# A change to a kernel

A Trainium2 kernel in Tile. Each change is traced through the code before it is run; then its result is given, and at the end why.

## The inputs

From the reference program:

~~~python
D_MODEL = 2048
BATCH = 1
SEQ = 256
DEPTH = 2
N_MIXERS = 2
N_A = (DEPTH + 1) // 2
N_B = DEPTH // 2
S5_WIDTH = D_MODEL
S5_GROUP = 16
S5_GROUPS = S5_WIDTH // S5_GROUP
S5_STATE = 64
S5_DT_MIN = 1e-3
S5_DT_MAX = 1e-1
LRU_WIDTH = ((4 * D_MODEL // 3 + 255) // 256) * 256
LRU_BLOCKS = 16
LRU_BLOCK = LRU_WIDTH // LRU_BLOCKS
LRU_C = 8.0
CONV_WIDTH = 4
FFN_HIDDEN = ((8 * D_MODEL // 3 + 255) // 256) * 256
N_MOD = 6
EPS = 1e-6
kernel_name = "adaln_hybrid_s5_rglru_swiglu"
~~~

The reference program's inputs, by name, type and shape:

~~~text
x: float32 [1, 256, 2048]
c: float32 [1, 2048]
norm_g: float32 [2, 2, 2048]
w_ada: float32 [2, 2048, 12288]
b_ada: float32 [2, 12288]
s5_w_in: float32 [1, 2048, 2048]
s5_lam_re: float32 [1, 128, 64]
s5_lam_im: float32 [1, 128, 64]
s5_log_dt: float32 [1, 128]
s5_b_re: float32 [1, 128, 64, 16]
s5_b_im: float32 [1, 128, 64, 16]
s5_c_re: float32 [1, 128, 16, 64]
s5_c_im: float32 [1, 128, 16, 64]
s5_d: float32 [1, 2048]
s5_w_glu: float32 [1, 2048, 4096]
lru_w_in: float32 [1, 2048, 5632]
lru_conv_w: float32 [1, 4, 1, 2816]
lru_conv_b: float32 [1, 2816]
lru_w_rg: float32 [1, 16, 176, 176]
lru_b_rg: float32 [1, 2816]
lru_w_ig: float32 [1, 16, 176, 176]
lru_b_ig: float32 [1, 2816]
lru_lam: float32 [1, 2816]
lru_w_out: float32 [1, 2816, 2048]
ffn_w_gu: float32 [2, 2048, 11264]
ffn_w_down: float32 [2, 5632, 2048]
final_g: float32 [2048]
~~~

## The kernel

This version passes the check below. Parts that the changes do not touch are left out, as marked.

~~~python
import math
from contextlib import ExitStack
import numpy as np
import concourse.bass as bass
import concourse.tile as tile
from concourse import mybir
from concourse._compat import with_exitstack
from concourse.masks import make_identity
F32 = mybir.dt.float32
F32R = mybir.dt.float32r
I32 = mybir.dt.int32
AF = mybir.ActivationFunctionType
ALU = mybir.AluOpType
ADD, SUB, MUL = ALU.add, ALU.subtract, ALU.mult
PSUM = bass.MemoryType.PSUM
P = 128
T = 256
MAGIC = 12582912.0
LOG2E = 1.4426950408889634
LN2_HI = 0.693359375
LN2_LO = -2.12194440e-4
TWO_PI_A = 6.28125
TWO_PI_B = 0.0019350051879882812
TWO_PI_C = 2.0 * math.pi - TWO_PI_A - TWO_PI_B
PI_LIM = 3.1415925
def bc(ap, axis, n):
    ap = ap.unsqueeze(axis)
    shape = list(ap.shape)
    shape[axis] = n
    return ap.to_broadcast(shape)
# ... lines 31 to 54 left out
class S5:
    def __init__(self, nc, const, gen, ps, lam, bcd, ident):
        self.nc, self.const, self.gen, self.ps = nc, const, gen, ps
        self.lam, self.bcd, self.ident = lam, bcd, ident
        self.work = None
        self.gt = {}
        self.bct = {}
    def load(self):
        self.lam_t = self.const.tile([P, 4, 64], F32, name="s5lam")
        self.nc.sync.dma_start(self.lam_t, self.lam)
    def load_bc(self, t):
        if t < 16:
            bct = self.gen.tile([P, 4, 4, 16], F32, tag="bct", bufs=2, name=f"bct{t}")
            self.nc.sync.dma_start(bct, self.bcd[t])
            self.bct[t] = bct
    def prep(self, w):
        nc, c = self.nc, self.const
        v, s = nc.vector, nc.scalar
        N = 64
        lr, li, ldt, self.dsk = (self.lam_t[:, i] for i in range(4))
        self.ag = c.tile([P, 2, N, 4], F32, name="s5ag")
        self.al = c.tile([P, 3, N, 5], F32, name="s5al")
        self.dec = c.tile([P, N], F32, name="s5dec")
        self.ph = c.tile([P, 2, 2, N, 8], F32, name="s5ph")
        self.gs = c.tile([P, 2, 4, 4, 32], F32, name="s5gs")
        self.ls = [c.tile([P, 2, 4, 5, 32], F32, name=f"s5ls{i}") for i in range(4)]
        self.d0 = [c.tile([P, 4, 64], F32, name=f"s5d0{i}") for i in range(2)]
        self.pT = self.ps.tile([P, 4, 4, 32], F32, tag="pt", bufs=1, name="s5pT")
# ... lines 83 to 87 left out
        def one(nm):
            return w.tile([P, N], F32, tag=nm, name=nm)
        def two(nm):
            return w.tile([P, 2, N], F32, tag=nm, name=nm)
        mm = w.tile([P, 2, N, 4], F32, name="prm")
        nn = w.tile([P, 2, N, 4], F32, name="prn")
# ... lines 94 to 97 left out
            def wide(x):
                if not k:
                    return bc(x, 1, 2)
                return bc(x, 2, k)
# ... lines 102 to 110 left out
        def normalise(a):
            m = mm[:, :, :, 0]
            v.tensor_tensor(m, a, a, MUL)
            v.tensor_tensor(m[:, 0], m[:, 0], m[:, 1], ADD)
            v.tensor_scalar(m[:, 0], m[:, 0], -0.5, 1.5, MUL, ADD)
            v.tensor_tensor(a, a, bc(m[:, 0], 1, 2), MUL)
# ... lines 117 to 195 left out
    def gen_gl(self, t):
        if t >= 16:
            return
        nc, g = self.nc, self.gen
        e = nc.gpsimd
        bct = self.bct.pop(t)
        sl = slice(4 * t, 4 * t + 4)
        B = [bct[:, i] for i in range(2)]
        C = [bct[:, 2 + i] for i in range(2)]
        m = [g.tile([P, 4, 5, 16], F32, tag=f"gm{i}", bufs=1, name=f"gm{i}_{t}") for i in range(2)]
        def prod(out, a, pw, n):
            e.tensor_tensor(out[:, :, 0:n], bc(a, 2, n), bc(pw, 3, 16), MUL)
        agr, agi = self.ag[:, 0, sl], self.ag[:, 1, sl]
        alr, ali, aln = (self.al[:, i, sl] for i in range(3))
        for (x, pr, pi, dst, n, op1, pi2, op2) in (
                (C, alr, ali, self.ls[t % 4], 5, SUB, aln, SUB),
                (B, agr, agi, self.gs, 4, SUB, agi, ADD)):
            for ri, (u, w_, op) in enumerate(((pr, pi, op1), (pi2, pr, op2))):
                prod(m[0], x[0], u, n)
                prod(m[1], x[1], w_, n)
                for h in range(2):
                    pp = slice(64 * h, 64 * h + 64)
                    e.tensor_tensor(dst[pp, ri, :, :, 16 * h:16 * h + 16], m[0][pp, :, 0:n], m[1][pp, :, 0:n], op)
    def gen_p(self, t):
        if t >= 16:
            return
        nc, g = self.nc, self.gen
        sl = slice(4 * t, 4 * t + 4)
        pt = g.tile([P, 2, 4, 8, 8], F32, tag="pt", bufs=2, name=f"pt{t}")
        lo = [bc(self.ph[:, i, 0, sl], 2, 8) for i in range(2)]
        hi = [bc(self.ph[:, i, 1, sl], 3, 8) for i in range(2)]
        for i, e in ((0, nc.gpsimd), (1, nc.vector if self.work else nc.gpsimd)):
            if e is nc.gpsimd:
                pm = [g.tile([P, 4, 8, 8], F32, tag=f"pm{j}", bufs=1, name=f"pm{i}{j}_{t}") for j in range(2)]
            else:
                pm = self.work.tile([P, 2, 4, 8, 8], F32, tag="sm", bufs=1, name=f"pm{i}_{t}")
                pm = [pm[:, 0], pm[:, 1]]
            e.tensor_tensor(pm[0], lo[0], hi[i], MUL)
            e.tensor_tensor(pm[1], lo[1], hi[1 - i], MUL)
            e.tensor_tensor(pt[:, i], pm[0], pm[1], ADD if i else SUB)
        d0 = self.d0[t % 2]
        nc.scalar.activation(d0[:, :, 1:64], bc(self.dec[:, sl], 2, 63), AF.Copy)
        self.gt.setdefault(t, {}).update(pt=pt, d0=d0)
    def gen2(self, t):
        if t >= 16:
            return []
        nc, g = self.nc, self.gen
        gs, ls, pt = self.gs, self.ls[t % 4], self.pT
        d = self.gt.setdefault(t, {})
        def tr(i):
            if i == 0:
                d["G"] = g.tile([P, 2, 4, 128], F32, tag="G", bufs=2, name=f"G{t}")
            pg = self.ps.tile([P, 4, 128], F32, tag="pg", bufs=1, name=f"pg{t}_{i}")
            for r in range(4):
                nc.tensor.transpose(pg[:, r], gs[:, i, r], self.ident)
            nc.scalar.activation(d["G"][:, i], pg, AF.Copy)
        def tt(r, i):
            for q in range(4):
                nc.tensor.matmul(pt[32 * q:32 * q + 32, r, q:4], gs[:, i, r, 3], ls[:, i, r, 0:4 - q],
                                 start=(i == 0), stop=(i == 1), tile_position=(0, 32 * q), skip_group_check=True)
        def ev():
            d["T"] = g.tile([P, 4, 4, 32], F32, tag="T", bufs=3, name=f"T{t}")
            for r in range(4):
                nc.vector.scalar_tensor_tensor(d["T"][:, r], self.ident.rearrange("p (q c) -> p q c", c=32),
                                               self.dsk[:, 4 * t + r:4 * t + r + 1], pt[:, r], MUL, ADD)
        o = [lambda: tr(0)]
        o += [lambda r=r: (tt(r, 0), tt(r, 1)) for r in range(4)]
        return o + [lambda: (ev(), tr(1))]
    def u2(self, t, u):
        nc = self.nc
        U = self.work.tile([P, 4, 64], F32, tag="U2", bufs=2, name=f"U2_{t}")
        for r in range(4):
            for q in range(4):
                nc.scalar.activation(U[32 * q:32 * q + 32, r], u[32 * r:32 * r + 32, 64 * q:64 * q + 64], AF.Copy)
        self.gt[t]["U"] = U
    def states(self, t):
# ... lines 272 to 276 left out
        G, U = d["G"], d["U"]
        st = {}
        def mm(i, rr):
            if i == 0 and rr == 0:
                st["pv"] = self.ps.tile([P, 2, 4, 64], F32, tag="pv", bufs=1, name=f"pv{t}")
            for r in (rr, rr + 1):
                nc.tensor.matmul(st["pv"][:, i, r], G[:, i, r], U[:, r], start=True, stop=True)
        def chain():
# ... lines 285 to 287 left out
            def wt(nm):
                return w.tile([P, 2, T], F32, tag=nm, bufs=1, name=f"{nm}_{t}")
# ... lines 290 to 296 left out
            S = w.tile([P, 2, 4, 64], F32, tag="S", bufs=1, name=f"S_{t}")
# ... lines 298 to 304 left out
    def outs(self, t, done):
# ... lines 306 to 310 left out
        st = {}
        def rnd(q, j):
            U, S, Tt = d["U"], d["S"], d["T"]
            if q == 0 and j == 0:
                st["py"] = self.ps.tile([P, 4, 64], F32, tag="py", bufs=1, name=f"py{t}")
            py = st["py"]
            k = 32 * (q + 1)
            for r in range(4):
# ... lines 319 to 322 left out
                else:
                    nc.tensor.matmul(py[o, q, 1:64], ls[:, j - 1, r, q + 1], S[:, j - 1, r, 0:63],
                                     start=False, stop=(j == 2), tile_position=(0, 32 * r), skip_group_check=True)
        def fin():
            del self.gt[t]
            done(t, st["py"].rearrange("p a b -> p (a b)"))
        return [lambda q=q: (rnd(q, 0), rnd(q, 1), rnd(q, 2)) for q in range(4)] + [fin]
class Stream:
    def __init__(self, nc, raw, spl, items, nraw, npiece, cond, condz, ones, raw_mod):
        self.nc, self.raw, self.spl = nc, raw, spl
        self.items, self.nraw, self.npiece = items, nraw, npiece
        self.cond, self.condz, self.ones, self.mod = cond, condz, ones, raw_mod
        self.loaded = 0
        self.done = 0
        self.tiles = {}
        self.pieces = []
        self.live = 0
        self.part = 0
        self.ps = None
        self.ew = None
        self.bank = None
    def load(self, upto):
        while self.loaded < min(upto, len(self.items)):
            kind, ap, n = self.items[self.loaded]
            t = self.raw.tile([P, 2048], F32, tag="raw", name=f"raw{self.loaded}")
            nk = n if kind == "w" else 16
            self.nc.sync.dma_start(t[:, 0:nk * P], ap)
            self.tiles[self.loaded] = t
            self.loaded += 1
    def step(self):
        nc = self.nc
        i = self.done
        self.load(i + self.nraw)
        kind, _, n = self.items[i]
        t = self.tiles[i]
        if kind != "w":
            getattr(self, "ada_" + kind)(t, n)
            self.done += 1
            return
        h = (n + 1) // 2
        a, b = ((0, h), (h, n))[self.part]
        k = b - a
        wh = self.spl.tile([P, 8, P], F32R, tag="wh", name=f"wh{i}_{a}")
        wl = self.spl.tile([P, 8, P], F32R, tag="wl", name=f"wl{i}_{a}")
        src = t[:, a * P:b * P]
        dh = wh[:, 0:k].rearrange("p k m -> p (k m)")
        nc.scalar.activation(dh, src, AF.Copy)
        nc.vector.tensor_tensor(wl[:, 0:k].rearrange("p k m -> p (k m)"), src, dh.bitcast(F32), SUB)
        for j in range(k):
            self.pieces.append((wh[:, j], wl[:, j], j == k - 1))
        self.live += 1
        self.part += 1
        if self.part == 2:
            self.part = 0
            self.done += 1
    def ada_a(self, t, n):
        self.nc.vector.tensor_tensor_reduce(t, t, self.cond, 1.0, 0.0, MUL, ADD, self.mod[:, n:n + 1])
    def ada_g(self, t, n):
        self.nc.gpsimd.tensor_tensor(t, t, self.cond, MUL)
        self.nc.scalar.activation(t, t, AF.Copy, accum_out=self.mod[:, n:n + 1])
    def ada_p(self, t, n):
        nc = self.nc
        q = n % 4
        if q == 0:
            self.bank = self.ps.tile([P, 512], F32, tag="pa", bufs=1, name=f"pa{n}")
        for c in range(4):
            nc.tensor.matmul(self.bank[32 * c:32 * c + 32], self.condz[:, 4 * q + c], t[:, 512 * c:512 * c + 512],
                             start=(q == 0), stop=(q == 3), tile_position=(0, 32 * c), skip_group_check=True)
        if q == 3:
            rows = self.ew.tile([P, 512], F32, tag="par", bufs=1, name=f"par{n}")
            nc.scalar.activation(rows, self.bank, AF.Copy)
            pc = self.ps.tile([P, 4], F32, tag="pa", bufs=1, name=f"pc{n}")
            for j in range(4):
                nc.tensor.matmul(pc[:, j:j + 1], rows[:, j * P:j * P + P], self.ones[:, 0:1], start=True, stop=True)
            nc.vector.tensor_copy(self.mod[:, n - 3:n + 1], pc)
    def upto(self, n):
        while self.done < n:
            self.step()
    def ahead(self):
        while self.done < len(self.items) and (self.live < self.npiece or self.items[self.done][0] != "w"):
            self.step()
    def next(self):
        if not self.pieces:
            self.ahead()
        self.cur = self.pieces.pop(0)
        return self.cur[0], self.cur[1]
    def used(self):
        if self.cur[2]:
            self.live -= 1
            self.ahead()
    def take(self, n):
        while len(self.pieces) < n:
            self.step()
        out, self.pieces = self.pieces[:n], self.pieces[n:]
        return out
    def free(self, n):
        self.live -= n
        self.ahead()
class Model:
    def __init__(self, ctx, tc, d, out):
        self.ctx, self.tc, self.nc, self.d, self.out = ctx, tc, tc.nc, d, out
        self.side = []
    def pump(self, n=1):
        while self.side and n:
            try:
                next(self.side[0])
                n -= 1
            except StopIteration:
                self.side.pop(0)
    def mac(self, bank, w, x, first, last):
        mm = self.nc.tensor.matmul
        wh, wl = w
        if first:
            mm(bank, wh, x, start=True, stop=False, skip_group_check=True)
            mm(bank[:, 0], wl, x[:, 0], start=False, stop=False, skip_group_check=True)
        else:
            mm(bank[:, 0], wl, x[:, 0], start=False, stop=False, skip_group_check=True)
            mm(bank, wh, x, start=False, stop=last, skip_group_check=True)
    def product(self, ps, rhs, nk, name):
        bank = ps.tile([P, 2, T], F32, tag="mm", name=name)
        for k in range(nk):
            self.mac(bank, self.st.next(), rhs(k), k == 0, k == nk - 1)
            self.st.used()
        return bank
    def product2(self, ps, rhs, names):
        banks = [ps.tile([P, 2, T], F32, tag="mm", name=n) for n in names]
        w = self.st.take(32)
        for k in range(16):
            for i in range(2):
                self.mac(banks[i], w[16 * i + k][0:2], rhs(k), k == 0, k == 15)
            if k % 8 == 7:
                self.st.free(2)
        return banks
    def halves(self, pool, bank, dst, name):
        nc = self.nc
        lo = pool.tile([P, T], F32, tag="evlo", bufs=2, name=f"lo_{name}")
        nc.scalar.activation(lo, bank[:, 1], AF.Copy)
        nc.vector.tensor_tensor(dst, bank[:, 0], lo, ADD)
    def split(self, dst, src):
        self.nc.scalar.activation(dst[:, 0], src, AF.Copy)
        self.nc.vector.tensor_tensor(dst[:, 1], src, dst[:, 0].bitcast(F32), SUB)
    def mods(self, layer, which):
        b = layer * 96 + which * 16
        m = self.mod[:, b:b + 16]
        self.nc.vector.tensor_tensor(m, self.modr[:, b:b + 16], self.bada[:, b:b + 16], ADD)
        return m
    def scale(self, layer, which):
        sc = self.mods(layer, 3 * which + 1)
        self.sh = self.mods(layer, 3 * which)
        self.gsc = self.gscs[:, layer, which]
        self.nc.vector.scalar_tensor_tensor(self.gsc, sc, 1.0, self.ng[:, 2 * layer + which], ADD, MUL)
    def sq_add(self, k):
        nc = self.nc
        if k == 0:
            nc.scalar.activation(self.acc, self.X[:, k], AF.Square)
            return
        sq = self.sqp.tile([P, T], F32, tag="sq", bufs=2, name=f"sq{k}")
        nc.scalar.activation(sq, self.X[:, k], AF.Square)
        if k < 15:
            nc.vector.tensor_tensor(self.acc, self.acc, sq, ADD)
        self.sq = sq
    def rstd(self, ps, name):
        nc = self.nc
        bank = ps.tile([P, 2, T], F32, tag="nrm", bufs=1, name=f"nrm_{name}")
        pn = bank[:, 0, 0:2]
        for h in range(2):
            nc.tensor.matmul(pn[:, h:h + 1], self.acc[:, h * P:h * P + P], self.ones[:, 0:1], start=True, stop=False)
            nc.tensor.matmul(pn[:, h:h + 1], self.sq[:, h * P:h * P + P], self.ones[:, 0:1], start=False, stop=True)
        var = self.ew.tile([P, 2], F32, tag="var", bufs=1, name=f"var_{name}")
        rs = self.ew.tile([P, 2], F32, tag="rs", bufs=1, name=f"rs_{name}")
        nc.vector.tensor_scalar(var, pn, 1.0 / 2048.0, 1e-6, MUL, ADD)
        nc.gpsimd.tensor_tensor(rs, var, self.mhalf, ALU.pow)
        dg = self.ew.tile([P, 2, P], F32, tag="dgn", bufs=1, name=f"dgn_{name}")
        bank = ps.tile([P, 2, T], F32, tag="nrm", bufs=1, name=f"nrb_{name}")
        for h in range(2):
            nc.vector.tensor_scalar(dg[:, h], self.ident, rs[:, h:h + 1], None, MUL)
            nc.tensor.matmul(bank[:, 0, h * P:h * P + P], self.ones, dg[:, h], start=True, stop=True)
        return bank[:, 0]
    def modulate(self, ps, name):
        nc = self.nc
        ts = {}
        def scaled(k):
            ts[k] = self.ew.tile([P, T], F32, tag="nt1", bufs=4, name=f"nt{name}_{k}")
            nc.scalar.activation(ts[k], self.X[:, k], AF.Copy, scale=self.gsc[:, k:k + 1])
        for k in (1, 3, 5, 7):
            scaled(k)
        rs = self.rstd(ps, name)
        rsb = self.ew.tile([P, T], F32, tag="rsb", bufs=1, name=f"rsb_{name}")
        nc.scalar.activation(rsb, rs, AF.Copy)
        def norm(k):
            if k >= 16:
                return
            if k % 2:
                nc.gpsimd.tensor_tensor(ts[k], ts[k], rsb, MUL)
            else:
                ts[k] = self.ew.tile([P, T], F32, tag="nt0", bufs=2, name=f"nt{name}_{k}")
                nc.vector.scalar_tensor_tensor(ts[k], self.X[:, k], self.gsc[:, k:k + 1], rs, MUL, MUL)
            nc.scalar.activation(self.H[:, k, 0], ts[k], AF.Identity, bias=self.sh[:, k:k + 1])
        def low(k):
            nc.vector.scalar_tensor_tensor(self.H[:, k, 1], ts[k], self.sh[:, k:k + 1],
                                           self.H[:, k, 0].bitcast(F32), ADD, SUB)
        norm(0)
        norm(1)
        norm(2)
        for k in range(0, 16, 2):
            low(k)
            norm(k + 3)
            norm(k + 4)
            low(k + 1)
            if k + 9 < 16:
                scaled(k + 9)
    def rhs_h(self, k):
        return self.H[:, k]
    def ffn(self, layer, perm, nxt):
        nc, tc = self.nc, self.tc
        with ExitStack() as c:
            hp = c.enter_context(tc.tile_pool(name=f"ffn{layer}", bufs=1))
            ps = c.enter_context(tc.tile_pool(name=f"ffnps{layer}", bufs=4, space=PSUM))
            self.ew = hp
            self.modulate(ps, f"f{layer}")
            hid = hp.tile([P, 22, 2, T], F32R, name=f"hid{layer}")
            for half in range(2):
                for j in range(22):
                    nm = f"{layer}_{half}_{j}"
                    if j == 0 and half == 0:
                        bg, bu = self.product2(ps, self.rhs_h, [f"g{nm}", f"u{nm}"])
                    else:
                        bg = self.product(ps, self.rhs_h, 16, f"g{nm}")
                        bu = self.product(ps, self.rhs_h, 16, f"u{nm}")
                    g = hp.tile([P, T], F32, tag="g", bufs=2, name=f"gs{nm}")
                    u = hp.tile([P, T], F32, tag="u", bufs=2, name=f"us{nm}")
                    self.halves(hp, bg, g, f"g{nm}")
                    nc.scalar.activation(g, g, AF.Silu)
                    self.halves(hp, bu, u, f"u{nm}")
                    nc.vector.tensor_tensor(u, g, u, MUL)
                    self.split(hid[:, j], u)
                    self.pump()
                if half == 0:
                    g2 = self.mods(layer, 5)
                elif nxt:
                    self.scale(*nxt)
                for m in range(16):
                    nm = f"{layer}_{half}_{m}"
                    bd = self.product(ps, lambda k: hid[:, k], 22, f"d{nm}")
                    x = self.X[:, m]
                    t = hp.tile([P, T], F32, tag="dt", bufs=2, name=f"dt{nm}")
                    gm = g2[:, m:m + 1]
                    nc.vector.scalar_tensor_tensor(t, bd[:, 1], gm, x, MUL, ADD)
                    if perm and half == 1:
                        nc.vector.scalar_tensor_tensor(
                            x.rearrange("p (m q) -> p q m", q=4), bd[:, 0].rearrange("p (q m) -> p q m", q=4), gm,
                            t.rearrange("p (q m) -> p q m", q=4), MUL, ADD)
                    else:
                        nc.vector.scalar_tensor_tensor(x, bd[:, 0], gm, t, MUL, ADD)
                    if half == 1:
                        self.sq_add(m)
                    self.pump()
    def s5_layer(self):
        nc, tc, d = self.nc, self.tc, self.d
        st = self.st
        Y = self.X
        with ExitStack() as c:
            const = c.enter_context(tc.tile_pool(name="s5c", bufs=1))
            gen = c.enter_context(tc.tile_pool(name="s5g", bufs=1))
            s5ps = c.enter_context(tc.tile_pool(name="s5ps", bufs=1, space=PSUM))
            s5 = S5(nc, const, gen, s5ps, d["s5lam"], d["s5bc"], self.ident)
            s5.load()
            s5.load_bc(0)
            s5.load_bc(1)
            with tc.tile_pool(name="s5prep", bufs=1) as pw, tc.tile_pool(name="nps0", bufs=1, space=PSUM) as ps:
                st.ps, st.ew = ps, pw
                prep = s5.prep(pw)
                next(prep)
                nc.vector.memset(s5.pT, 0.0)
                for i in range(32):
                    st.step()
                    if i == 3:
                        nc.sync.dma_start(self.X, d["x"])
                    next(prep, None)
                    if i == 20:
                        for _ in prep:
                            pass
                        s5.gen_gl(0)
                        s5.gen_p(0)
                        s5.load_bc(2)
                        for f in s5.gen2(0):
                            f()
                    if i == 22:
                        for k in range(16):
                            self.sq_add(k)
                self.scale(0, 0)
            with tc.tile_pool(name="s5nrm", bufs=1) as pw, tc.tile_pool(name="nps1", bufs=1, space=PSUM) as ps:
                self.ew = pw
                self.modulate(ps, "s5")
                s5.gen_gl(1)
            s5.work = c.enter_context(tc.tile_pool(name="s5w", bufs=1))
            mm = c.enter_context(tc.tile_pool(name="s5mm", bufs=2, space=PSUM))
            st.ps, st.ew = mm, s5.work
            def gelu(t, py):
                nc.scalar.activation(Y[:, t], py, AF.Gelu_apprx_tanh)
            for t in range(18):
                fill = s5.outs(t - 2, gelu) + s5.states(t - 1) + s5.gen2(t + 1)
                if t < 16:
                    bank = mm.tile([P, T], F32, tag="mm", name=f"in{t}")
                    for k in range(16):
                        wh, wl = st.next()
                        h = self.H[:, k]
                        nc.tensor.matmul(bank, wh, h[:, 0], start=(k == 0), stop=False)
                        nc.tensor.matmul(bank, wh, h[:, 1], start=False, stop=False)
                        nc.tensor.matmul(bank, wl, h[:, 0], start=False, stop=(k == 15))
                        st.used()
                        n = -(-len(fill) // (16 - k))
                        for f in fill[:n]:
                            f()
                        fill = fill[n:]
                    s5.u2(t, bank)
                    s5.gen_p(t + 1)
                    s5.gen_gl(t + 2)
                    s5.load_bc(t + 3)
                for f in fill:
                    f()
                if t == 16:
                    for k in range(15):
                        self.split(self.H[:, k], Y[:, k])
            self.split(self.H[:, 15], Y[:, 15])
        with ExitStack() as c:
            wk = c.enter_context(tc.tile_pool(name="glu", bufs=1))
            ps = c.enter_context(tc.tile_pool(name="glups", bufs=4, space=PSUM))
            nc.sync.dma_start(self.X, d["x"])
            g1 = None
            for m in range(16):
                if m == 0:
# ... lines 655 to 662 left out
                v = wk.tile([P, T], F32, tag="v", bufs=2, name=f"vv{m}")
                g = wk.tile([P, T], F32, tag="g", bufs=2, name=f"gg{m}")
# ... lines 665 to 670 left out
    def lru_prep(self, const, pw):
        nc, d, v = self.nc, self.d, self.nc.vector
        self.prm = prm = const.tile([P, 8, 22], F32, name="lrup")
        nc.sync.dma_start(prm, d["lruv"])
        self.nh = const.tile([P, 2, 22], F32, name="lrunh")
        self.hb = const.tile([P, 2, 22], F32, name="lruhb")
# ... lines 677 to 679 left out
        z, w, q, sm, a = (pw.tile([P, 22], F32, name=f"lp{i}") for i in range(5))
        v.tensor_scalar(z, lam, -1.0, None, MUL)
        v.tensor_tensor(a, lam, z, ALU.min)
        yield from exp_ops(nc, [pw.tile([P, 22], F32, name=f"lex{i}") for i in range(7)], w, a)
# ... lines 684 to 694 left out
        v.scalar_tensor_tensor(sm, z, 0.0, sm, ALU.max, ADD)
        v.tensor_scalar(self.nh[:, 0], sm, -2.0, None, MUL)
        v.tensor_scalar(self.nh[:, 1], sm, -4.0, None, MUL)
    def lru_layer(self):
        nc, tc, d = self.nc, self.tc, self.d
        v, s, e = nc.vector, nc.scalar, nc.gpsimd
        with ExitStack() as c:
            big = c.enter_context(tc.tile_pool(name="lrub", bufs=1))
            ps = c.enter_context(tc.tile_pool(name="lrups", bufs=4, space=PSUM))
            prm = self.prm
            xb = big.tile([P, 22, T], F32, name="xb")
            xr = [big.tile([P, T + 4], F32, name=f"xr{i}") for i in range(2)]
            for i in range(2):
                v.memset(xr[i][:, 0:4], 0.0)
            with tc.tile_pool(name="lrun", bufs=1) as nw:
                self.ew = nw
                self.modulate(ps, "lru")
            wk = c.enter_context(tc.tile_pool(name="lruw", bufs=1))
            offs = [0]
            for j in range(22):
                offs.append(offs[-1] + len(lru_ks(j)))
            wri = {}
            def load_ri(j):
                if j < 22:
                    n = offs[j + 1] - offs[j]
                    wri[j] = wk.tile([P, 4, 2, P], F32, tag="wri", bufs=2, name=f"wri{j}")
                    nc.sync.dma_start(wri[j][:, 0:n], d["lruri"][:, offs[j]:offs[j + 1]])
            load_ri(0)
            load_ri(1)
            R = [dict() for _ in range(22)]
            G = [dict() for _ in range(22)]
            def wt(nm, j, bufs):
                return wk.tile([P, T], F32, tag=nm, bufs=bufs, name=f"{nm}{j}")
            def r0(j):
                ks = lru_ks(j)
                w = wri.pop(j)
                R[j]["ps"] = ps.tile([P, 2, T], F32, tag="ri", bufs=2, name=f"ri{j}")
                for i in range(2):
                    for a, k in enumerate(ks):
                        nc.tensor.matmul(R[j]["ps"][:, i], w[:, a, i], xb[:, k],
                                         start=(a == 0), stop=(a == len(ks) - 1))
                load_ri(j + 2)
            def r1(j):
                r = R[j]
                for nm in ("tr", "ti", "tau", "ex"):
                    r[nm] = wt(nm, j, 4 if nm != "tr" else 2)
                for i, nm in enumerate(("tr", "ti")):
                    s.activation(r[nm], r["ps"][:, i], AF.Tanh, bias=self.hb[:, i, j:j + 1], scale=0.5)
                for i, (nm, f) in enumerate((("tau", AF.Tanh), ("ex", AF.Exp))):
                    n = self.nh[:, i, j:j + 1]
                    s.activation(r[nm], r["tr"], f, bias=n, scale=n)
            def r2(j):
                r = R[j]
                r["a"] = wt("av", j, 4)
                tau, ex, a = r["tau"], r["ex"], r["a"]
                v.tensor_scalar(ex, ex, 0.5, 0.5, MUL, ADD)
                v.scalar_tensor_tensor(r["ti"], r["ti"], 1.0, xb[:, j], ADD, MUL)
                v.scalar_tensor_tensor(a, tau, -1.0, ex, ADD, MUL)
                v.scalar_tensor_tensor(ex, a, 2.0, ex, ADD, MUL)
                v.scalar_tensor_tensor(a, tau, 1.0, ex, ADD, MUL)
            def r3(j):
                if j % 2 == 0:
                    return
                for i in (j - 1, j):
                    s.activation(R[i]["tau"], R[i]["tau"], AF.Sqrt, scale=-1.0)
                for i in (j - 1, j):
                    r = R[i]
                    e.tensor_tensor(r["ti"], r["ti"], r["ex"], MUL)
                    e.tensor_tensor(r["tau"], r["tau"], r["ti"], MUL)
            def r4(j):
                if j % 2 == 0:
                    return
                for i in (j - 1, j):
                    v.tensor_tensor_scan(xb[:, i], R[i]["a"], R[i]["tau"], 0.0, MUL, ADD)
                    R[i].clear()
            def g0(j):
                G[j]["ps"] = self.product(ps, self.rhs_h, 16, f"lg{j}")
            def g1(j):
                g = G[j]
                g["g"], g["q"] = wt("gl", j, 3), wt("gq", j, 3)
                self.halves(wk, g["ps"], g["g"], f"lg{j}")
                s.activation(g["q"], g["g"], AF.Square)
            def g2(j):
                g = G[j]
                v.tensor_scalar(g["q"], g["q"], 0.044715, 1.0, MUL, ADD)
                e.tensor_tensor(g["q"], g["q"], g["g"], MUL)
                s.activation(g["q"], g["q"], AF.Tanh, scale=0.7978845608028654)
            def g3(j):
                g = G[j]
                v.scalar_tensor_tensor(g["g"], g["q"], 1.0, g["g"], ADD, MUL)
                v.scalar_tensor_tensor(xb[:, j], g["g"], 0.5, xb[:, j], MUL, MUL)
                g.clear()
                if j < 6:
                    self.split(dst[j], xb[:, j])
            ext = big.tile([P, 6, 2, T], F32R, name="yext")
            dst = [ext[:, k] for k in range(6)] + [self.H[:, k] for k in range(16)]
            def x0(j):
                if j < 2:
                    bank = first[j]
                else:
                    bank = self.product(ps, self.rhs_h, 16, f"xb{j}")
                x = xr[j % 2]
                self.halves(wk, bank, x[:, 4:], f"xb{j}")
                s.activation(xb[:, j], x[:, 4:], AF.Identity, bias=prm[:, 4, j:j + 1], scale=prm[:, 3, j:j + 1])
                for q in range(2, -1, -1):
                    v.scalar_tensor_tensor(xb[:, j], x[:, 1 + q:1 + q + T], prm[:, q, j:j + 1], xb[:, j], MUL, ADD)
            first = self.product2(ps, self.rhs_h, ["xb0", "xb1"])
            steps = ((x0, 0), (g0, 22), (r0, 3), (r4, 6), (r3, 5), (r2, 4), (r1, 3), (g3, 24), (g2, 23), (g1, 22))
            for it in range(46):
                for f, lag in steps:
                    if 0 <= it - lag < 22:
                        f(it - lag)
            for k in range(6, 22):
                self.split(dst[k], xb[:, k])
            g1v = self.mods(1, 2)
            for m in range(16):
                if m == 14:
                    self.scale(1, 1)
                bd = self.product(ps, lambda k: dst[k], 22, f"wo{m}")
                x = self.X[:, m]
                t = wk.tile([P, T], F32, tag="dt", bufs=2, name=f"dto{m}")
# ... lines 816 to 819 left out
    def run(self):
        nc, tc, ctx, d = self.nc, self.tc, self.ctx, self.d
        const = ctx.enter_context(tc.tile_pool(name="const", bufs=1))
        main = ctx.enter_context(tc.tile_pool(name="main", bufs=1))
        raw = ctx.enter_context(tc.tile_pool(name="raw", bufs=NRAW))
        spl = ctx.enter_context(tc.tile_pool(name="spl", bufs=NPIECE))
        self.ident = const.tile([P, P], F32, name="ident")
        make_identity(nc, self.ident)
        self.ones = const.tile([P, P], F32, name="ones")
        nc.vector.memset(self.ones, 1.0)
        self.mhalf = const.tile([P, 2], F32, name="mhalf")
        nc.vector.memset(self.mhalf, -0.5)
        condz = const.tile([P, 16, 32], F32, name="condz")
        nc.vector.memset(condz, 0.0)
        condt = const.tile([P, 16], F32, name="condt")
        nc.sync.dma_start(condt, d["ct"])
        nc.scalar.activation(condz[:, :, 0], condt, AF.Silu)
        self.bada = const.tile([P, 192], F32, name="bada")
        self.ng = const.tile([P, 5, 16], F32, name="ng")
        self.modr = const.tile([P, 192], F32, name="modr")
        self.mod = const.tile([P, 192], F32, name="mod")
        self.gscs = const.tile([P, 2, 2, 16], F32, name="gscs")
        self.acc = const.tile([P, T], F32, name="acc")
        self.sqp = const
        cond = main.tile([P, 2048], F32, name="cond")
        self.X = main.tile([P, 16, T], F32, name="X")
        self.H = main.tile([P, 16, 2, T], F32R, name="H")
        kinds = {}
        def ada(a, b, kind="a"):
            o = []
            for n in range(a, b):
                k = kind[(n - a) % len(kind)]
                kinds[n] = k
                o.append((k, d["wada"][n], n))
            return o
        def mix(w, a, num, den=1, lead=0):
            o, a = [], list(a)
            acc = 0
            for i, x in enumerate(w):
                o.append(x)
                acc += num if i >= lead else 0
                while a and acc >= den:
                    o.append(a.pop(0))
                    acc -= den
            return o + a
        win = [("w", d["s5win"][m], 16) for m in range(16)]
        wglu = [("w", d["s5glu"][m], 16) for m in range(32)]
        gu = [[[("w", d[f"gu{l}"][h, m], 16) for m in range(44)] for h in range(2)] for l in range(2)]
        dn = [[[("w", d[f"dn{l}"][h, m], 11) for m in range(32)] for h in range(2)] for l in range(2)]
        lin = [("w", d["lruin"][m], 16) for m in range(44)]
        lout = [("w", d["lruout"][m], 11) for m in range(32)]
        items = ada(0, 32, PLAN[0]) + mix(win, ada(32, 56, PLAN[1]), 3, 2) + mix(wglu, ada(56, 80, PLAN[2]), 1)
        items += mix(gu[0][0], ada(80, 96), 1, 2)
        items += mix(dn[0][0], ada(96, 112), 1, 2) + mix(gu[0][1], ada(112, 144), 4, 5) + dn[0][1]
        items += mix(lin[:22], ada(144, 144), 1, 2) + mix(lin[22:] + lout, ada(144, 176, PLAN[3]), 2, 3)
        items += mix(gu[1][0], ada(176, 192), 1, 2)
        items += dn[1][0] + gu[1][1] + dn[1][1]
        assert all(KINDS[n] == k for n, k in kinds.items())
        self.st = Stream(nc, raw, spl, items, NRAW, NPIECE, cond, condz, self.ones, self.modr)
        self.st.load(NRAW)
        nc.sync.dma_start(self.ng, d["gains"])
        nc.sync.dma_start(self.bada, d["bada"])
        nc.sync.dma_start(cond, d["c"].to_broadcast([P, 2048]))
        nc.scalar.activation(cond, cond, AF.Silu)
        self.s5_layer()
        with ExitStack() as c:
            lp = c.enter_context(tc.tile_pool(name="lrup", bufs=1))
            self.side.append(self.lru_prep(lp, lp))
            self.ffn(0, True, (1, 0))
            self.lru_layer()
        self.ffn(1, False, None)
        with ExitStack() as c:
            self.ew = c.enter_context(tc.tile_pool(name="fin", bufs=1))
            ps = c.enter_context(tc.tile_pool(name="finps", bufs=1, space=PSUM))
            rs = self.rstd(ps, "fin")
            for k in range(16):
                o = self.ew.tile([P, T], F32, tag="o", bufs=4, name=f"o{k}")
                nc.vector.scalar_tensor_tensor(o, self.X[:, k], self.ng[:, 4, k:k + 1], rs, MUL, MUL)
                nc.sync.dma_start(self.out[k], o)
NRAW = 4
NPIECE = 4
PLAN = ("p", "ppppaaaa", "a", "g")
def kinds_of():
    o = []
    for a, b, kind in ((0, 32, PLAN[0]), (32, 56, PLAN[1]), (56, 80, PLAN[2]), (80, 144, "a"), (144, 176, PLAN[3]),
                       (176, 192, "a")):
        o += [kind[(n - a) % len(kind)] for n in range(a, b)]
    return o
KINDS = kinds_of()
def lru_ks(j):
    b0, b1 = (128 * j) // 176, (128 * j + 127) // 176
    return list(range((176 * b0) // 128, (176 * (b1 + 1) - 1) // 128 + 1))
@with_exitstack
def trunk(ctx, tc, d, out):
    with tc.manual_schedule():
        Model(ctx, tc, d, out).run()
def lay_out(i):
    def blocks(w, nk):
        K, M = w.shape
        return w.reshape(K // (P * nk), nk, P, M // P, P).transpose(3, 0, 2, 1, 4).reshape(-1, P, nk * P)
    def pair(w, nk):
        b = blocks(w, nk)
        h = b.shape[0] // 2
        return np.stack([b[:h], b[h:]], 1).reshape(b.shape)
    def cols(a):
        a = a.reshape(a.shape[:-1] + (a.shape[-1] // P, P))
        return np.moveaxis(a, -1, 0)
# ... lines 927 to 930 left out
    w = i["w_ada"].transpose(0, 2, 1).reshape(192, P, 2048)
    o["wada"] = np.empty_like(w)
    for n, k in enumerate(KINDS):
        if k != "p":
            o["wada"][n] = w[n]
        elif n % 4 == 0:
            q = i["w_ada"][n // 96][:, n % 96 * P:n % 96 * P + 512]
            o["wada"][n:n + 4] = q.reshape(4, 4, P, 512).transpose(0, 2, 1, 3).reshape(4, P, 2048)
    o["bada"] = cols(i["b_ada"]).reshape(P, 192)
    o["gains"] = cols(np.concatenate([i["norm_g"].reshape(4, 2048), i["final_g"][None]], 0))
    o["s5win"] = blocks(i["s5_w_in"][0], 16)
    o["s5glu"] = pair(i["s5_w_glu"][0], 16)
    def states(a):
        return a.reshape(64, 2, 64).transpose(1, 2, 0).reshape(P, 64)
    ldt = np.broadcast_to(i["s5_log_dt"][0][:, None], (P, 64))
    dsk = np.broadcast_to(i["s5_d"][0].reshape(64, 1, 32), (64, 4, 32)).transpose(1, 2, 0).reshape(P, 64)
    o["s5lam"] = np.stack([states(i["s5_lam_re"][0]), states(i["s5_lam_im"][0]), states(ldt), dsk], 1)
    def group(a):
        return a.reshape(16, 4, 2, 64, 16).transpose(0, 2, 3, 1, 4).reshape(16, P, 4, 16)
# ... lines 950 to 971 left out
def kernel(**inputs):
# ... lines 973 to 976 left out
    for name, a in lay_out({k: np.asarray(v) for k, v in inputs.items()}).items():
        arrays[f"in_{name}"] = a
        d[name] = nc.dram_tensor(f"in_{name}", a.shape, mybir.dt.from_np(a.dtype), kind="ExternalInput").ap()
    out = nc.dram_tensor("out_0_dram", (16, P, T), F32, kind="ExternalOutput").ap()
# ... lines 981 to 986 left out
~~~

## The check

Each version is built for the chip and then run in the instruction-level simulator with its race detector on. The run must end, and the outputs must be finite and agree with the reference within bounds. A version can fail by a data race, a semaphore race, a deadlock, NaN or inf, wrong values, a read of memory that it has not written, or a refusal by the build. The simulator fills memory that was never written with NaN and refuses most reads of bytes that still belong to an earlier tile. Tile gives a tile its slot at its first write; tiles of one tag take their slots in the order in which the code first writes them, while other ready work may be reordered; a deadlock over slots is found when the kernel is built.

## Change 1, to the kernel above

~~~diff
--- before.py
+++ after.py
@@ -207,15 +207,19 @@
             e.tensor_tensor(out[:, :, 0:n], bc(a, 2, n), bc(pw, 3, 16), MUL)
         agr, agi = self.ag[:, 0, sl], self.ag[:, 1, sl]
         alr, ali, aln = (self.al[:, i, sl] for i in range(3))
+        for ri in range(2):
+            for h in range(2):
+                pp = slice(64 * h, 64 * h + 64)
+                nc.scalar.activation(self.gs[pp, ri, :, 3, 16 * h:16 * h + 16], B[ri][pp], AF.Copy)
         for (x, pr, pi, dst, n, op1, pi2, op2) in (
                 (C, alr, ali, self.ls[t % 4], 5, SUB, aln, SUB),
-                (B, agr, agi, self.gs, 4, SUB, agi, ADD)):
+                (B, agr[:, :, 0:3], agi[:, :, 0:3], self.gs, 3, SUB, agi[:, :, 0:3], ADD)):
             for ri, (u, w_, op) in enumerate(((pr, pi, op1), (pi2, pr, op2))):
                 prod(m[0], x[0], u, n)
                 prod(m[1], x[1], w_, n)
                 for h in range(2):
                     pp = slice(64 * h, 64 * h + 64)
-                    e.tensor_tensor(dst[pp, ri, :, :, 16 * h:16 * h + 16], m[0][pp, :, 0:n], m[1][pp, :, 0:n], op)
+                    e.tensor_tensor(dst[pp, ri, :, 0:n, 16 * h:16 * h + 16], m[0][pp, :, 0:n], m[1][pp, :, 0:n], op)
     def gen_p(self, t):
         if t >= 16:
             return
@@ -341,6 +345,7 @@
         self.ps = None
         self.ew = None
         self.bank = None
+        self.rows = None
     def load(self, upto):
         while self.loaded < min(upto, len(self.items)):
             kind, ap, n = self.items[self.loaded]
@@ -377,9 +382,6 @@
             self.done += 1
     def ada_a(self, t, n):
         self.nc.vector.tensor_tensor_reduce(t, t, self.cond, 1.0, 0.0, MUL, ADD, self.mod[:, n:n + 1])
-    def ada_g(self, t, n):
-        self.nc.gpsimd.tensor_tensor(t, t, self.cond, MUL)
-        self.nc.scalar.activation(t, t, AF.Copy, accum_out=self.mod[:, n:n + 1])
     def ada_p(self, t, n):
         nc = self.nc
         q = n % 4
@@ -388,19 +390,35 @@
         for c in range(4):
             nc.tensor.matmul(self.bank[32 * c:32 * c + 32], self.condz[:, 4 * q + c], t[:, 512 * c:512 * c + 512],
                              start=(q == 0), stop=(q == 3), tile_position=(0, 32 * c), skip_group_check=True)
+        if q == 1:
+            self.rows_out()
         if q == 3:
             rows = self.ew.tile([P, 512], F32, tag="par", bufs=1, name=f"par{n}")
             nc.scalar.activation(rows, self.bank, AF.Copy)
-            pc = self.ps.tile([P, 4], F32, tag="pa", bufs=1, name=f"pc{n}")
+            self.rows = (rows, n)
+    ada_q = ada_p
+    def rows_out(self):
+        if self.rows:
+            nc, (rows, n) = self.nc, self.rows
+            pc = self.ps.tile([P, 4], F32, tag="pc", bufs=1, name=f"pc{n}")
             for j in range(4):
                 nc.tensor.matmul(pc[:, j:j + 1], rows[:, j * P:j * P + P], self.ones[:, 0:1], start=True, stop=True)
             nc.vector.tensor_copy(self.mod[:, n - 3:n + 1], pc)
+            self.rows = None
+    def fill(self, n):
+        while n and self.done < len(self.items) and self.items[self.done][0] == "q":
+            self.step()
+            n -= 1
     def upto(self, n):
         while self.done < n:
             self.step()
-    def ahead(self):
-        while self.done < len(self.items) and (self.live < self.npiece or self.items[self.done][0] != "w"):
+    def ahead(self, n=1000):
+        while n and self.done < len(self.items):
+            kind = self.items[self.done][0]
+            if kind == "q" or kind == "w" and self.live >= self.npiece:
+                return
             self.step()
+            n -= 1
     def next(self):
         if not self.pieces:
             self.ahead()
@@ -481,33 +499,39 @@
         if k < 15:
             nc.vector.tensor_tensor(self.acc, self.acc, sq, ADD)
         self.sq = sq
-    def rstd(self, ps, name):
-        nc = self.nc
-        bank = ps.tile([P, 2, T], F32, tag="nrm", bufs=1, name=f"nrm_{name}")
-        pn = bank[:, 0, 0:2]
-        for h in range(2):
-            nc.tensor.matmul(pn[:, h:h + 1], self.acc[:, h * P:h * P + P], self.ones[:, 0:1], start=True, stop=False)
-            nc.tensor.matmul(pn[:, h:h + 1], self.sq[:, h * P:h * P + P], self.ones[:, 0:1], start=False, stop=True)
+    def norm_stat(self, ps, name):
+        nc, st = self.nc, self.st
         var = self.ew.tile([P, 2], F32, tag="var", bufs=1, name=f"var_{name}")
         rs = self.ew.tile([P, 2], F32, tag="rs", bufs=1, name=f"rs_{name}")
-        nc.vector.tensor_scalar(var, pn, 1.0 / 2048.0, 1e-6, MUL, ADD)
+        banks = [ps.tile([P, 2, T], F32, tag="nrm", bufs=2, name=f"nrm{h}_{name}") for h in range(2)]
+        for h in range(2):
+            nc.tensor.matmul(banks[h][:, 0, 0:1], self.acc[:, h * P:h * P + P], self.ones[:, 0:1],
+                             start=True, stop=False)
+        st.ps, st.ew = ps, self.ew
+        st.fill(2)
+        for h in range(2):
+            nc.tensor.matmul(banks[h][:, 0, 0:1], self.sq[:, h * P:h * P + P], self.ones[:, 0:1],
+                             start=False, stop=True)
+            nc.vector.tensor_scalar(var[:, h:h + 1], banks[h][:, 0, 0:1], 1.0 / 2048.0, 1e-6, MUL, ADD)
         nc.gpsimd.tensor_tensor(rs, var, self.mhalf, ALU.pow)
+        st.fill(2)
+        st.ahead(1)
         dg = self.ew.tile([P, 2, P], F32, tag="dgn", bufs=1, name=f"dgn_{name}")
-        bank = ps.tile([P, 2, T], F32, tag="nrm", bufs=1, name=f"nrb_{name}")
+        bank = ps.tile([P, 2, T], F32, tag="nrm", bufs=2, name=f"nrb_{name}")
         for h in range(2):
             nc.vector.tensor_scalar(dg[:, h], self.ident, rs[:, h:h + 1], None, MUL)
             nc.tensor.matmul(bank[:, 0, h * P:h * P + P], self.ones, dg[:, h], start=True, stop=True)
+        st.ahead(1)
         return bank[:, 0]
-    def modulate(self, ps, name):
-        nc = self.nc
+    def norm_apply(self, rs, name):
+        nc, st = self.nc, self.st
         ts = {}
         def scaled(k):
             ts[k] = self.ew.tile([P, T], F32, tag="nt1", bufs=4, name=f"nt{name}_{k}")
             nc.scalar.activation(ts[k], self.X[:, k], AF.Copy, scale=self.gsc[:, k:k + 1])
-        for k in (1, 3, 5, 7):
+        rsb = self.ew.tile([P, T], F32, tag="rsb", bufs=1, name=f"rsb_{name}")
+        for k in (1, 3, 5):
             scaled(k)
-        rs = self.rstd(ps, name)
-        rsb = self.ew.tile([P, T], F32, tag="rsb", bufs=1, name=f"rsb_{name}")
         nc.scalar.activation(rsb, rs, AF.Copy)
         def norm(k):
             if k >= 16:
@@ -524,6 +548,7 @@
         norm(0)
         norm(1)
         norm(2)
+        scaled(7)
         for k in range(0, 16, 2):
             low(k)
             norm(k + 3)
@@ -531,6 +556,10 @@
             low(k + 1)
             if k + 9 < 16:
                 scaled(k + 9)
+            if k == 2:
+                st.rows_out()
+    def modulate(self, ps, name):
+        self.norm_apply(self.norm_stat(ps, name), name)
     def rhs_h(self, k):
         return self.H[:, k]
     def ffn(self, layer, perm, nxt):
@@ -599,7 +628,7 @@
                     if i == 3:
                         nc.sync.dma_start(self.X, d["x"])
                     next(prep, None)
-                    if i == 20:
+                    if i == 18:
                         for _ in prep:
                             pass
                         s5.gen_gl(0)
@@ -607,14 +636,19 @@
                         s5.load_bc(2)
                         for f in s5.gen2(0):
                             f()
+                        s5.gen_gl(1)
+                    if i == 26:
+                        nc.sync.dma_start(self.cond, d["c"].to_broadcast([P, 2048]))
+                        nc.scalar.activation(self.cond, self.cond, AF.Silu)
                     if i == 22:
                         for k in range(16):
                             self.sq_add(k)
+                st.rows_out()
                 self.scale(0, 0)
             with tc.tile_pool(name="s5nrm", bufs=1) as pw, tc.tile_pool(name="nps1", bufs=1, space=PSUM) as ps:
                 self.ew = pw
                 self.modulate(ps, "s5")
-                s5.gen_gl(1)
+            st.rows_out()
             s5.work = c.enter_context(tc.tile_pool(name="s5w", bufs=1))
             mm = c.enter_context(tc.tile_pool(name="s5mm", bufs=2, space=PSUM))
             st.ps, st.ew = mm, s5.work
@@ -706,9 +740,10 @@
             xr = [big.tile([P, T + 4], F32, name=f"xr{i}") for i in range(2)]
             for i in range(2):
                 v.memset(xr[i][:, 0:4], 0.0)
-            with tc.tile_pool(name="lrun", bufs=1) as nw:
+            with tc.tile_pool(name="lrun", bufs=1) as nw, tc.tile_pool(name="lrunps", bufs=1, space=PSUM) as nps:
                 self.ew = nw
-                self.modulate(ps, "lru")
+                self.modulate(nps, "lru")
+            rps = c.enter_context(tc.tile_pool(name="lrurps", bufs=2, space=PSUM))
             wk = c.enter_context(tc.tile_pool(name="lruw", bufs=1))
             offs = [0]
             for j in range(22):
@@ -728,7 +763,7 @@
             def r0(j):
                 ks = lru_ks(j)
                 w = wri.pop(j)
-                R[j]["ps"] = ps.tile([P, 2, T], F32, tag="ri", bufs=2, name=f"ri{j}")
+                R[j]["ps"] = rps.tile([P, 2, T], F32, tag="ri", bufs=2, name=f"ri{j}")
                 for i in range(2):
                     for a, k in enumerate(ks):
                         nc.tensor.matmul(R[j]["ps"][:, i], w[:, a, i], xb[:, k],
@@ -804,7 +839,10 @@
                 for f, lag in steps:
                     if 0 <= it - lag < 22:
                         f(it - lag)
-            for k in range(6, 22):
+                if it == 44:
+                    for k in range(6, 14):
+                        self.split(dst[k], xb[:, k])
+            for k in range(14, 22):
                 self.split(dst[k], xb[:, k])
             g1v = self.mods(1, 2)
             for m in range(16):
@@ -844,14 +882,8 @@
         cond = main.tile([P, 2048], F32, name="cond")
         self.X = main.tile([P, 16, T], F32, name="X")
         self.H = main.tile([P, 16, 2, T], F32R, name="H")
-        kinds = {}
-        def ada(a, b, kind="a"):
-            o = []
-            for n in range(a, b):
-                k = kind[(n - a) % len(kind)]
-                kinds[n] = k
-                o.append((k, d["wada"][n], n))
-            return o
+        def ada(a, b):
+            return [(KINDS[n], d["wada"][n], n) for n in range(a, b)]
         def mix(w, a, num, den=1, lead=0):
             o, a = [], list(a)
             acc = 0
@@ -868,19 +900,19 @@
         dn = [[[("w", d[f"dn{l}"][h, m], 11) for m in range(32)] for h in range(2)] for l in range(2)]
         lin = [("w", d["lruin"][m], 16) for m in range(44)]
         lout = [("w", d["lruout"][m], 11) for m in range(32)]
-        items = ada(0, 32, PLAN[0]) + mix(win, ada(32, 56, PLAN[1]), 3, 2) + mix(wglu, ada(56, 80, PLAN[2]), 1)
-        items += mix(gu[0][0], ada(80, 96), 1, 2)
-        items += mix(dn[0][0], ada(96, 112), 1, 2) + mix(gu[0][1], ada(112, 144), 4, 5) + dn[0][1]
-        items += mix(lin[:22], ada(144, 144), 1, 2) + mix(lin[22:] + lout, ada(144, 176, PLAN[3]), 2, 3)
-        items += mix(gu[1][0], ada(176, 192), 1, 2)
+        items = ada(0, 32) + mix(win, ada(32, 60), 7, 4)
+        items += mix(wglu, ada(60, 80), 2, 3) + gu[0][0][:1] + ada(80, 84) + mix(gu[0][0][1:], ada(84, 96), 1, 2)
+        items += mix(dn[0][0], ada(96, 106), 1, 3) + mix(gu[0][1], ada(106, 130), 11, 20)
+        items += mix(dn[0][1], ada(130, 140), 1, 3)
+        items += lin[:1] + ada(140, 144) + lin[1:22] + mix(lin[22:] + lout, ada(144, 176), 2, 3)
+        items += gu[1][0][:1] + ada(176, 180) + mix(gu[1][0][1:], ada(180, 192), 1, 2)
         items += dn[1][0] + gu[1][1] + dn[1][1]
-        assert all(KINDS[n] == k for n, k in kinds.items())
+        assert sorted(x[2] for x in items if x[0] != "w") == list(range(192))
         self.st = Stream(nc, raw, spl, items, NRAW, NPIECE, cond, condz, self.ones, self.modr)
         self.st.load(NRAW)
         nc.sync.dma_start(self.ng, d["gains"])
         nc.sync.dma_start(self.bada, d["bada"])
-        nc.sync.dma_start(cond, d["c"].to_broadcast([P, 2048]))
-        nc.scalar.activation(cond, cond, AF.Silu)
+        self.cond = cond
         self.s5_layer()
         with ExitStack() as c:
             lp = c.enter_context(tc.tile_pool(name="lrup", bufs=1))
@@ -891,21 +923,14 @@
         with ExitStack() as c:
             self.ew = c.enter_context(tc.tile_pool(name="fin", bufs=1))
             ps = c.enter_context(tc.tile_pool(name="finps", bufs=1, space=PSUM))
-            rs = self.rstd(ps, "fin")
+            rs = self.norm_stat(ps, "fin")
             for k in range(16):
                 o = self.ew.tile([P, T], F32, tag="o", bufs=4, name=f"o{k}")
                 nc.vector.scalar_tensor_tensor(o, self.X[:, k], self.ng[:, 4, k:k + 1], rs, MUL, MUL)
                 nc.sync.dma_start(self.out[k], o)
 NRAW = 4
 NPIECE = 4
-PLAN = ("p", "ppppaaaa", "a", "g")
-def kinds_of():
-    o = []
-    for a, b, kind in ((0, 32, PLAN[0]), (32, 56, PLAN[1]), (56, 80, PLAN[2]), (80, 144, "a"), (144, 176, PLAN[3]),
-                       (176, 192, "a")):
-        o += [kind[(n - a) % len(kind)] for n in range(a, b)]
-    return o
-KINDS = kinds_of()
+KINDS = "p" * 32 + "ppppaaaappppaaaappppaaaapppp" + "a" * 20 + "q" * 4 + "a" * 56 + "q" * 4 + "a" * 32 + "q" * 4 + "a" * 12
 def lru_ks(j):
     b0, b1 = (128 * j) // 176, (128 * j + 127) // 176
     return list(range((176 * b0) // 128, (176 * (b1 + 1) - 1) // 128 + 1))
~~~

### Trace

1. The hunks in order.
- gen_gl: row 3 of `gs` is now written by ACT as a copy of B. The Pool loop writes rows 0 to 2.
- Stream: adds the field `rows`, drops `ada_g`, and makes `ada_q = ada_p`. `rows_out` takes over the second half of the old `q == 3` branch, with a new PSUM tag `pc`. `fill` is new, and `ahead` gets a count and stops at kind "q".
- norm: `rstd` becomes `norm_stat` (tag `nrm`, bufs 2) and `modulate` is split. `norm_apply` calls `st.rows_out()` at k == 2.
- s5_layer: prep drains at i == 18, `gen_gl(1)` moves there, and the `cond` DMA and Silu move to i == 26. `st.rows_out()` is added after the 32 steps and again after the `nps1` block.
- lru_layer: new pools `lrunps` and `lrurps`, and earlier splits for dst 6 to 13.
- run: new item order and a new KINDS string; the final norm calls `norm_stat`.

2. Row 3 of gs. `self.gs[pp, ri, :, 3, 16 * h:16 * h + 16]` is [64, 4, 16], as is `B[ri][pp]`. Output and input start at the same partition, 0 or 64, and both are fp32 in SBUF. The copy equals the old value only if `ag[..., 3]` is 1 + 0i. The lines that fill `ag` are left out (prep), so this stays open and carries no verdict. Rows 0 to 2 use n = 3 on `agr[:, :, 0:3]`, so the shapes agree.

3. KINDS. Lengths are 32 + 28 + 20 + 4 + 56 + 4 + 32 + 4 + 12 = 192. n = 80..83, 140..143 and 176..179 are "q". The last four of the 28, n = 56..59, are "pppp", and n = 60..79 are "a".

4. Item order. `mix(win, ada(32, 60), 7, 4)` emits 16 * 7 / 4 = 28 ada items, the last after win[15]. The first item is a "w" (acc 7, then one ada, acc 3). wglu with 60..79 gives 32 * 2 / 3, room for 21 against 20 needed. Then come `gu[0][0][:1]` and `ada(80, 84)`. The numbering assert holds.

5. cond. Does an item read `cond` before i == 26? The 32 steps of the first loop are all kind "p", which read `condz`. The first "a" is n = 36, in the win loop. The DMA and Silu are issued before it on the same tile, so Tile orders the read. Closed.

6. PSUM banks. In the s5 loop, s5ps holds pt, pg, pv and py (4), and s5mm holds mm x 2, pa and pc (4): 8 of 8. ffn: mm x 4, nrm x 2, pa, pc = 8. lru norm: mm x 4 beside lrunps nrm x 2, pa, pc = 8. Later lrurps adds 2 after lrunps has closed. nps1 needs 2 beside 4. All fit.

7. norm_stat. The `nrm` tag rotates 2 slots over three tiles. nrm0 is last read by its `tensor_scalar` into `var[:, 0:1]`, before the first write of the third tile, so no slot cycle appears. Each accumulating group has its own bank, so the second `start=True` cannot clear the first group's bits, which the Trainium skill's PSUM page gives as the hazard of two open groups in one bank. In s5, items[32] is "w", so `fill` does nothing and the two `ahead(1)` calls split its two halves.

8. Deferred rows, first phase. At n = 3, `self.rows = (rows, n)`. At n = 5, `if q == 1: self.rows_out()` writes `mod[:, 0:4]`. The last group, n = 28..31, sets rows at n = 31. `st.rows_out()` before `self.scale(0, 0)` flushes it while nps0 and s5prep are open. Columns 0 to 31 are complete there. Closed.

9. Deferred rows, s5 loop. Groups 32..35, 40..43, 48..51 and 56..59 run with `st.ps, st.ew = mm, s5.work`. n = 41 flushes 35, n = 49 flushes 43, n = 57 flushes 51. n = 59 sets `self.rows = (rows, 59)`, with the `par` tile in pool s5w. Who flushes it?
- The added `st.rows_out()` after the nps1 block stands before `s5.work = ...`, ahead of the whole loop, when `rows` is None.
- The loop `for t in range(18)` has no such call added.
- n = 60..79 are "a", so no `q == 1` step runs `ada_p`.
- The glu block is partly left out, but it is unchanged, and `rows_out` did not exist before the change.
The next caller is n = 81, reached by `st.fill(2)` in the norm_stat of ffn(0).

10. What is read in between. `mods(0, 3)` reads `modr[:, 48:64]`, and `scale(0, 1)` calls it for the shift of the first ffn. `ffn` calls `self.modulate` first, with no `scale` inside before it, so `self.sh` and `self.gsc` for that norm must be set before ffn is entered; the calling line is among those left out of s5_layer. At that point `modr[:, 56:60]` has never been written: `modr` is a plain const tile without a memset, and the only writer of those four columns is the `tensor_copy` in `rows_out` with n = 59. In the old code that copy ran inside `ada_p` at n = 59.

11. The late flush. At n = 81, `rows_out` matmuls from `rows`, a tile of pool s5w, whose ExitStack closed before the glu block opened. `glu` and `ffn0` tiles may occupy those bytes. So the second reader also uses a tile whose pool has closed. If the release waited for this late read, a slot cycle with glu tiles could arise instead; the printed lines do not settle which the builder does. Either way the flush comes after the read of step 10.

12. The later groups. In ffn(0), n = 83 sets rows and `norm_apply` flushes at k == 2 with hp and ps open. The same holds for 143 in lru, inside lrun and lrunps, and for 179 in ffn(1). These close.

13. Early split. At it == 44, dst 6..13 are H[0..7]. The last `g0` reader of H is j = 21 at it 43. xb[13] is finished by g3 at it 37. Closed by those lags.

14. Weighing. The missing flush for n = 56..59 does not depend on the schedule: the program order lacks any writer of `modr[:, 56:60]` before its reader, and the rows tile is later read out of a closed pool. The first is a read of memory that does not hold the intended data. NaN reaching X through the shift, or a build-time slot cycle, are the other shapes it could take. The forecast is a failure by a read of unwritten or given-back memory.

Verdict before the run: it reads memory that it has not written, or goes out of bounds (chance of passing: 4 in 100).

### Result

The version read memory that it had not written, or went out of bounds.

~~~text
RuntimeError: Attempt to read data for sbuf tensor modr_85 (id: 13) accessed memory that's partially uninitialized
~~~

## Trying a fix

Steps 9 and 10 found it. `modr_85` (id 13) is the `modr` tile, read by `mods(0, 3)` over columns 48 to 63 while columns 56 to 59 still wait in `self.rows` after n = 59. The flush must come inside s5_layer's first `ExitStack`.

~~~diff
--- before.py
+++ after.py
@@ -677,4 +677,5 @@
                     f()
                 if t == 16:
+                    st.rows_out()
                     for k in range(15):
                         self.split(self.H[:, k], Y[:, k])
~~~

Item n = 59 is stepped near the end of t = 13, so t = 16 writes columns 56 to 59 while s5w and s5mm are open. It reuses tag `pc`; PSUM stays at 8 banks. The q groups flush in their norms. Left risks are hidden so far: the unit power assumed for row 3 of `gs`, and n = 79, which now completes only around m = 13 of the glu block, whose `scale` call is left out. Chance of passing: 77 in 100.

The patched version gave wrong values.

~~~text
output 0 (1, 256, 2048): relative error 9.909e-01 (under 2e-2 is asked for); farthest at (0, 162, 1423): -26.808401107788086 for 48.429264068603516
~~~

### A second try, on top of the first

The unwritten read is gone, and another fault that it hid now shows. The message gives relative error 9.909e-01 against 2e-2, farthest at (0, 162, 1423). KINDS marks n = 80..83, 140..143 and 176..179 as "q", and `ada_q = ada_p` multiplies `t` as four slices of 512 output columns over 128 input rows. `lay_out` builds that block only for "p": `if k != "p":` sends the twelve "q" items to `o["wada"][n] = w[n]`, one output column per partition. Their dot products mix unrelated weights, so twelve `modr` columns, all in gates, are wrong. The new kind in KINDS set it off. The repair must give "q" the block layout; each run starts at a multiple of 4, so the existing branch serves. Marking them "p" would defeat `fill`.

~~~diff
--- before.py
+++ after.py
@@ -958,5 +958,5 @@
     o["wada"] = np.empty_like(w)
     for n, k in enumerate(KINDS):
-        if k != "p":
+        if k == "a":
             o["wada"][n] = w[n]
         elif n % 4 == 0:
~~~

KINDS holds only "a", "p" and "q", so both matmul kinds now get the blocks that `ada_p` reads, and no on-chip instruction, tile or count changes. Blocks at 80, 140 and 176 each stay inside one layer. The main risk is the copy of B into row 3 of `gs`: it is right only if the left-out prep lines put the discretisation factor elsewhere than in `ag`. The message alone cannot separate that from the gate error. Chance of passing: 77 in 100.

The patched version passed the check.

The patched version passes. The run bears out the layout cause and, within the bounds, the copy of B into row 3 of `gs`; it was not run on a chip. The patch cures the fault and keeps every part of the change: "q" items stay on `ada_p` and only host data differs. The flush of the first try stays needed. That try named `mods(0, 3)` as the reader flatly, though its calling line is left out.

## Why change 1 failed

Two rules decide. The first is the check's own: no read before a write. Before the change each item filled its columns of `modr` in its own step or, for a "p" group, in its last one, and n = 56..59 were "a" items, written by `ada_a`. A chip would be harmed too, because by the code the shift takes columns that hold no computed value.

The second is the kernel's own: the host layout of an item must match the routine that its kind selects. Both layouts of `wada` fill [P, 2048] with finite numbers, so nothing but the comparison with the reference can tell them apart. Before the change only "p" items reached `ada_p`, and `if k != "p":` separated the two layouts rightly.

The trace in hindsight. Steps 9 and 10 decided the first failure. Step 10 is false in "In the old code that copy ran inside `ada_p` at n = 59": there `PLAN[2]` was "a", so `ada_a` wrote those columns. Step 10 also rested on the left-out call of `scale(0, 1)`. Step 11's slot cycle was a guess, and the first run shows that the build succeeded. Its late read of `rows` from a closed pool is absent from the patched version, where the flush at t == 16 empties `self.rows` first. Step 2's doubt about `ag` row 3 is eased by the pass, since the patches leave that copy alone. Steps 3 and 12 listed the "q" groups but missed their layout in `lay_out`, which gave the wrong values of the second run.

To carry over. When a change defers a write to a later call, list every group that sets the pending state, and find the flush that follows the last one before its reader and before its pool closes. When a new kind letter is added, check every comparison against the old letters, host layout included.
